# A change to a kernel

A Trainium2 kernel in Tile. Each change is traced through the code before it is run; then its result is given, and at the end why.

## The inputs

From the reference program:

~~~python
D_MODEL = 1024
BATCH = 1
SEQ = 256
DEPTH = 2
CTX_LEN = 256
GRID_W = 64
EPS = 1e-6
N_HEADS = 8
HEAD_DIM = 64
V_DIM = 2 * HEAD_DIM
Q_WIDTH = N_HEADS * 2 * HEAD_DIM
K_WIDTH = N_HEADS * 2 * HEAD_DIM
V_WIDTH = N_HEADS * V_DIM
ATTN_WIDTH = V_WIDTH
Q_BLOCK = 128
ROPE_THETA = 10000.0
AXIS_DIM = HEAD_DIM // 2
ROPE_PAIRS = AXIS_DIM // 2
POOL_WINDOWS = (2, 4, 8, 16)
POOL_GROUPS = len(POOL_WINDOWS)
POOL_WIDTH = 512
POOL_GROUP_DIM = POOL_WIDTH // POOL_GROUPS
N_BRANCHES = 2
OFF_POOL = 0
OFF_Q = OFF_POOL + POOL_WIDTH
OFF_K = OFF_Q + Q_WIDTH
OFF_V = OFF_K + K_WIDTH
OFF_G = OFF_V + V_WIDTH
IN_WIDTH = OFF_G + N_BRANCHES * D_MODEL
D_FF = 2752
N_EXPERTS = 8
TOP_K = 2
D_FF_EXPERT = 1408
N_DENSE = (DEPTH + 1) // 2
N_MOE = DEPTH // 2
kernel_name = "hybrid_pool_diffattn_moe_dit"
_drawn_inputs = setup_inputs
def setup_inputs(seed: int = 0) -> dict:
    key = jax.random.key(seed)
    ks = iter(jax.random.split(key, 32))
    def nrm(shape, scale):
        return jax.random.normal(next(ks), shape, jnp.float32) * scale
    D = D_MODEL
    return {
        "x": nrm((BATCH, SEQ, D), 1.0),
        "c": nrm((BATCH, D), 1.0),
        "ctx": nrm((BATCH, CTX_LEN, D), 1.0),
        "c_ctx": nrm((D,), 1.0),
        "w_mod": nrm((DEPTH, D, 6 * D), 0.5 * D ** -0.5),
        "b_mod": nrm((DEPTH, 6 * D), 0.02),
        "norm1_g": 1.0 + nrm((DEPTH, D), 0.02),
        "norm2_g": 1.0 + nrm((DEPTH, D), 0.02),
        "w_in": nrm((DEPTH, D, IN_WIDTH), D ** -0.5),
        "pool_w": nrm((DEPTH, POOL_GROUPS, POOL_GROUP_DIM, POOL_GROUP_DIM), POOL_GROUP_DIM ** -0.5),
        "pool_scale": 1.0 + nrm((DEPTH, POOL_WIDTH), 0.1),
        "lam_q1": nrm((DEPTH, HEAD_DIM), 0.1),
        "lam_k1": nrm((DEPTH, HEAD_DIM), 0.1),
        "lam_q2": nrm((DEPTH, HEAD_DIM), 0.1),
        "lam_k2": nrm((DEPTH, HEAD_DIM), 0.1),
        "subln_g": 1.0 + nrm((DEPTH, V_DIM), 0.02),
        "w_pool_proj": nrm((DEPTH, POOL_WIDTH, D), POOL_WIDTH ** -0.5),
        "w_attn_proj": nrm((DEPTH, ATTN_WIDTH, D), ATTN_WIDTH ** -0.5),
        "w_out": nrm((DEPTH, D, D), D ** -0.5),
        "ffn_w1": nrm((N_DENSE, D, D_FF), D ** -0.5),
        "ffn_w3": nrm((N_DENSE, D, D_FF), D ** -0.5),
        "ffn_w2": nrm((N_DENSE, D_FF, D), D_FF ** -0.5),
        "router_w": nrm((N_MOE, D, N_EXPERTS), D ** -0.5),
        "moe_w1": nrm((N_MOE, N_EXPERTS, D, D_FF_EXPERT), D ** -0.5),
        "moe_w3": nrm((N_MOE, N_EXPERTS, D, D_FF_EXPERT), D ** -0.5),
        "moe_w2": nrm((N_MOE, N_EXPERTS, D_FF_EXPERT, D), D_FF_EXPERT ** -0.5),
        "final_g": 1.0 + nrm((D,), 0.02),
    }
def setup_inputs(seed=0):
    import zlib
    import numpy as np
    out = dict(_drawn_inputs(seed))
    spreads = {}
    factors = {'norm1_g': 5.57,
     'norm2_g': 3.097,
     'lam_q1': 5.113,
     'lam_k1': 5.009,
     'lam_q2': 5.644,
     'lam_k2': 5.085,
     'subln_g': 7.727,
     'final_g': 2.796}
    for name, (base, spread) in spreads.items():
        noise = np.random.default_rng([zlib.crc32(name.encode()), seed]).standard_normal(out[name].shape)
        drawn = base * np.exp(spread * noise) if base else spread * noise
        out[name] = __import__('jax').numpy.asarray(drawn.astype(out[name].dtype))
    for name, factor in factors.items():
        out[name] = (out[name] * factor).astype(out[name].dtype)
    return out
~~~

## The kernel

This version passes the check below. Parts that the changes do not touch are left out, as marked.

~~~python
import math
from contextlib import ExitStack
import numpy as np
import concourse.bass as bass
import concourse.tile as tile
from concourse import mybir
F32 = mybir.dt.float32
F32R = mybir.dt.float32r
I32 = mybir.dt.int32
BF = mybir.dt.bfloat16
AF = mybir.ActivationFunctionType
OP = mybir.AluOpType
AX = mybir.AxisListType
PSUM = bass.MemoryType.PSUM
D, T, NT, KD = 1024, 256, 512, 8
NH, HD, PW, GRID = 8, 64, 512, 64
DFF, NE, DFE = 2752, 8, 1408
# ... lines 18 to 20 left out
MOE_COLS = ((0, 512), (512, 512), (1024, 384))
SHUF = [(j + 16) % 32 for j in range(32)]
C_BMOD, C_G1, C_G2, C_PS, C_SUB, C_LAM, C_L = 0, 48, 56, 64, 68, 69, 73
C_FIN, C_EPS, C_N = 2 * C_L, 2 * C_L + 8, 2 * C_L + 9
K_COS, K_SIN, K_ID, K_TRI, K_INV, K_IOTA, K_LT, K_N = 0, 256, 512, 640, 768, 1792, 2048, 2112
def lam_init(l):
    return 0.8 - 0.6 * math.exp(-0.3 * l)
def constants():
# ... lines 29 to 32 left out
    axis, half, pair = d // 32, (d % 32) // 16, d % 16
# ... lines 34 to 47 left out
class Stream:
    def __init__(self):
        self.parts, self.at, self.n = [], {}, 0
    def add(self, key, a):
        if a is not None:
            self.parts.append(np.ascontiguousarray(a, dtype=a.dtype).reshape(128, -1))
            n = self.parts[-1].shape[1]
            self.at[key] = (self.n, n)
            self.n += 128 * n
    def flat(self):
        return np.concatenate([p.ravel() for p in self.parts])
def blk(w):
# ... lines 60 to 68 stand in the diff
        u, q, kk, v, g = np.split(w, [512, 1536, 2560, 3584], axis=1)
        for j in range(0, 4, 2):
            s.add(("u", l, j), np.stack([blk(u[:, (j + a) * 128:(j + a + 1) * 128]) for a in (0, 1)], 1))
        for h in range(NH):
            c = slice(h * 128, (h + 1) * 128)
            s.add(("qk", l, h), np.stack([blk(q[:, c]), blk(kk[:, c])], 1))
# ... lines 75 to 97 left out
        for nm, ww in (("m1", i["moe_w1"][0, e]), ("m3", i["moe_w3"][0, e])):
# ... lines 99 to 120 left out
class Kern:
    def __init__(self, tc, st, ins, out, at):
        self.tc, self.nc, self.st, self.ins, self.out, self.at = tc, tc.nc, st, ins, out, at
        self.n = 0
    def name(self, s):
        self.n += 1
        return f"{s}_{self.n}"
    def t(self, pool, shape, dt=F32, tag=None, bufs=None):
        return pool.tile(shape, dt, name=self.name(tag), tag=tag, bufs=bufs)
    def setup(self):
        nc, tc, st = self.nc, self.tc, self.st
# ... lines 132 to 146 stand in the diff
    def late_consts(self):
# ... lines 148 to 155 stand in the diff
        nc.vector.memset(self.onesD, 1.0 / D)
        self.onesH = cp.tile([128, 128], F32, name="onesH")
        nc.vector.memset(self.onesH, 1.0 / 128)
        self.ones1 = cp.tile([128, 128], F32, name="ones1")
# ... lines 160 to 162 left out
    def bank(self, tag):
        return self.t(self.ps, [128, 512], F32, tag=tag, bufs={"mm": 3, "sc": 3, "tr": 1, "o": 1}[tag])
    def anybank(self):
        self.rr = (getattr(self, "rr", -1) + 1) % 8
        return self.bank(("mm", "sc", "mm", "sc", "tr", "mm", "sc", "o")[self.rr])
    def src(self, key):
        o, n = self.at[key]
        a = self.ins["wst"]
        return bass.AP(tensor=a.tensor, offset=a.offset + o, ap=[[n, 128], [1, n]]), n
    def wload(self, key):
        nc = self.nc
        ap, n = self.src(key)
        raw = self.t(self.wp, [128, 2048], F32, tag="raw", bufs=3)
        nc.sync.dma_start(raw[:, :n], ap)
        return self.split_w(raw, n)
    def split_w(self, raw, n, step=1024):
        nc, r = self.nc, []
        for c in range(0, n, step):
            m = min(step, n - c)
            hi = self.t(self.wp, [128, 1024], F32R, tag="whi", bufs=4)
            lo = self.t(self.wp, [128, 1024], F32R, tag="wlo", bufs=4)
            nc.scalar.copy(hi[:, :m], raw[:, c:c + m])
            nc.vector.tensor_sub(lo[:, :m], raw[:, c:c + m], hi[:, :m].bitcast(F32))
            r.append((hi, lo))
        return r
    def split(self, x, hi, lo):
        self.nc.scalar.copy(hi, x)
        self.nc.vector.tensor_sub(lo, x, hi.bitcast(F32))
    def mm3(self, out, a, b, start, stop):
        mm = self.nc.tensor.matmul
        mm(out, a[0], b[0], start=start, stop=False)
        mm(out, a[0], b[1], start=False, stop=False)
        mm(out, a[1], b[0], start=False, stop=stop)
    @staticmethod
    def wb(halves, b, n=128):
        per = 1024 // n
        hi, lo = halves[b // per]
        s = slice((b % per) * n, (b % per + 1) * n)
        return hi[:, s], lo[:, s]
# ... lines 202 to 208 stand in the diff
            nc.vector.scalar_tensor_tensor(junk, raw, 1.0, self.sil[:, s], op0=OP.mult, op1=OP.mult,
                                           accum_out=self.mod[l][:, c, k, s:s + 1])
        n = 2 if ctx else 1
        nc.vector.tensor_scalar_add(self.mod[l][:, c, k, :n], self.mod[l][:, c, k, :n],
                                    self.col(l, C_BMOD + c * 8 + k))
        if c in (1, 4):
            self.nc.vector.tensor_scalar(self.modA[:, l, c // 4, k, :n], self.mod[l][:, c, k, :n], 1.0,
                                         self.col(l, (C_G1, C_G2)[c // 4] + k), op0=OP.add, op1=OP.mult)
    def lam(self):
        nc = self.nc
        for l in range(2):
            p = self.t(self.cp, [128, 2], F32, tag="lamp", bufs=2)
            o = l * C_L + C_LAM
            nc.vector.tensor_mul(p, self.vec[:, o:o + 2], self.vec[:, o + 2:o + 4])
            b = self.bank("o")
            nc.tensor.matmul(b[:, :2], self.ones1, p, start=True, stop=True)
            e = self.t(self.cp, [128, 2], F32, tag="lame", bufs=2)
            nc.scalar.activation(e, b[:, :2], AF.Exp)
# ... lines 227 to 260 stand in the diff
        per, r = 512 // n, []
        for i in range(0, count, per):
# ... lines 263 to 286 stand in the diff
        nc.sync.dma_start(inv, self.ins["cst"][:, K_INV:K_INV + 4 * T])
        pwr = self.t(pool, [128, 512], F32, tag="pwr", bufs=1)
        nc.sync.dma_start(pwr, self.src(("pw", l))[0])
        pwh = self.t(pool, [128, 512], F32R, tag="pwh", bufs=1)
# ... lines 291 to 295 left out
        for g in range(4):
# ... lines 297 to 317 left out
            self.split(m.rearrange("p s t -> p (s t)"), mh, ml)
            if g == 0:
                self.split(pwr, pwh, pwl)
            b = self.bank("sc")
            c = slice(g * 128, (g + 1) * 128)
# ... lines 323 to 338 stand in the diff
        return hi, lo
# ... lines 340 to 368 stand in the diff
        bo = self.bank("o")
        for s in range(nq // T):
            k0, nk = (0, NT) if s == 0 else (T, T)
            kt0, nkt = k0 // 128, nk // 128
            aT = (self.t(pool, [128, nkt, T], F32R, tag=f"aTh{s}", bufs=1),
                  self.t(pool, [128, nkt, T], F32R, tag=f"aTl{s}", bufs=1))
            for qt in range(2):
                c0 = s * T + qt * 128
                sm = self.t(pool, [128, 8], F32, tag="sm", bufs=4)
                es, bs = [], []
                for m in range(2):
                    r = slice(64 * m, 64 * m + 64)
# ... lines 381 to 390 stand in the diff
                nc.vector.tensor_mul(sm[:, 7:8], sm[:, 7:8], self.lamc[:, l, 1:2])
                a = self.t(pool, [128, 512], F32, tag="a", bufs=2)
                nc.scalar.activation(a[:, :nk], es[0][:, :nk], AF.Copy, scale=sm[:, 6:7])
                nc.vector.scalar_tensor_tensor(a[:, :nk], es[1][:, :nk], sm[:, 7:8], a[:, :nk],
                                               op0=OP.mult, op1=OP.add)
                bt = self.bank("tr")
                for kt in range(nkt):
                    nc.tensor.transpose(bt[:, kt * 128:(kt + 1) * 128], a[:, kt * 128:(kt + 1) * 128], self.ident)
                c = slice(qt * 128, (qt + 1) * 128)
                self.split(bt[:, :nk].rearrange("p (k q) -> p k q", q=128), aT[0][:, :, c], aT[1][:, :, c])
# ... lines 401 to 411 stand in the diff
    def merge(self, pool, l, h, pool_y, attn_y, n, x_load):
        nc = self.nc
# ... lines 414 to 426 stand in the diff
                    self.split(y, *p)
                    psp.append(p)
                for y in attn_y:
# ... lines 430 to 435 stand in the diff
                self.mm3(pa[:, :n], self.wb(wa, k), asp[k], k == 0, k == KD - 1)
            pp = self.anybank()
            for k in range(4):
# ... lines 439 to 466 stand in the diff
    def ffn(self, pool, h, x, n, fill):
        nc = self.nc
        for f0, f1 in FF_GROUPS:
# ... lines 470 to 482 stand in the diff
                else:
                    s3 = self.t(pool, [64, n], F32, tag="s3", bufs=1)
                    nc.scalar.activation(s1[:64], b1[:64, :n], AF.Silu)
                    nc.scalar.copy(s3, b1[64:, :n])
                    nc.vector.tensor_mul(s1[:64], s1[:64], s3)
                    self.split(s1[:64], t[0][:64], t[1][:64])
                ts.append(t)
# ... lines 490 to 505 stand in the diff
        cst = self.ins["cst"]
        nc.sync.dma_start(tab[:, :128], cst[:, K_TRI:K_TRI + 128])
        nc.sync.dma_start(tab[:, 128:448], cst[:, K_IOTA:K_IOTA + 320])
# ... lines 509 to 521 stand in the diff
                if k % 4 == 0:
                    bt[tt] = self.bank("sc")
                nc.tensor.transpose(bt[tt][:, (k % 4) * 128:(k % 4 + 1) * 128], a, self.ident)
                if k % 4 == 3:
                    self.split(bt[tt], self.tok[0][tt][k // 4], self.tok[1][tt][k // 4])
        lg = self.t(pool, [128, 2, NE], F32, tag="lg", bufs=1)
        for tt in range(2):
# ... lines 529 to 538 left out
        sel = self.t(pool, [128, 2, NE], F32, tag="sel", bufs=1)
        nc.vector.reduce_sum(sel, g4, axis=AX.X)
        nc.vector.tensor_scalar(sel, sel, 1.5, None, op0=OP.is_lt)
# ... lines 542 to 545 left out
        for tt in range(2):
# ... lines 547 to 551 left out
        for tt in range(2):
            nc.vector.tensor_scalar(gw[:, tt], gt[:, tt], mx[:, tt, 3:4], None, op0=OP.mult)
        self.gate = [self.t(pool, [128, 2, NE], F32R, tag=f"gate{i}", bufs=1) for i in range(2)]
# ... lines 555 to 558 left out
        nc.tensor.matmul(bp[:, NE:2 * NE], tri, sel[:, 1], start=False, stop=True)
        nc.tensor.matmul(bp[:, 2 * NE:3 * NE], self.ones1, sel[:, 0], start=True, stop=False)
        nc.tensor.matmul(bp[:, 2 * NE:3 * NE], self.ones1, sel[:, 1], start=False, stop=True)
        self.place = self.t(pool, [128, 2, NE], F32, tag="place", bufs=1)
        nc.vector.scalar_tensor_tensor(self.place, bp[:, :2 * NE].rearrange("p (t e) -> p t e", t=2), 1.0, sel,
                                       op0=OP.add, op1=OP.mult)
# ... lines 565 to 647 stand in the diff
            for ff in range(f, min(f + 2, 11)):
                hi, lo = w[ff - f]
                for i in range(2):
                    c = slice(i * 512, (i + 1) * 512)
                    self.mm3(bo[i], (tT[0][:, ff], tT[1][:, ff]), (hi[:, c], lo[:, c]), ff == 0, ff == 10)
        og = [[self.page(512, F32R) for _ in range(2)] for _ in range(2)]
        for i in range(2):
            o = self.t(pool, [128, 512], F32, tag="mt", bufs=2)
# ... lines 656 to 661 stand in the diff
        self.setup()
        self.ones()
        fillers = []
# ... lines 665 to 669 left out
        def fill(n):
            for _ in range(n):
                f = next(fillers, None)
                if f:
                    self.mod_tile(*f)
        with tc.tile_pool(name="start", bufs=1) as sp:
            x = []
# ... lines 677 to 691 stand in the diff
                x = []
                with tc.issue_after(after.ins):
                    for k in range(KD):
                        x.append(self.page())
                        nc.scalar.dma_start(x[k], xin[:, k])
# ... lines 697 to 726 stand in the diff
                                               op0=OP.mult, op1=OP.mult)
                nc.sync.dma_start(self.out[:, k], o)
def kernel(**inputs):
    import concourse.bacc as _bacc
    from concourse.bass_utils import run_bass_kernel_spmd as _run
    i = {k: np.asarray(v) for k, v in inputs.items()}
    st = lay_out(i)
    xx = np.concatenate([i["x"][0], i["ctx"][0]], 0)
# ... lines 735 to 740 stand in the diff
        "cst": constants(),
        "router": np.ascontiguousarray(i["router_w"][0].reshape(KD, 128, NE).transpose(1, 0, 2)),
    }
# ... lines 744 to 751 left out
~~~

## The check

Each version is built for the chip and then run in the instruction-level simulator with its race detector on. The run must end, and the outputs must be finite and agree with the reference within bounds. A version can fail by a data race, a semaphore race, a deadlock, NaN or inf, wrong values, a read of memory that it has not written, or a refusal by the build. The simulator fills memory that was never written with NaN and refuses most reads of bytes that still belong to an earlier tile. Tile gives a tile its slot at its first write; tiles of one tag take their slots in the order in which the code first writes them, while other ready work may be reordered; a deadlock over slots is found when the kernel is built. The race detector takes semaphore waits and drains, with what follows from them, as order. Queue order serves between TensorE's matmuls and transposes, except in the row-tile case below; on another engine it does not order a compute instruction's write after an earlier compute instruction's read, whatever the distance. It also counts as data races, when nothing orders them, two engines on one PSUM bank and 32-partition quadrant, reads included; two matmuls from different row tiles of one tiling mode into one bank and quadrant; and two Pool instructions in which different Q7 cores both read or both write the same 16 partitions, the cores being counted from each operand's start partition. A wait on an engine's compute instruction covers its earlier compute instructions. Most reads of SBUF or PSUM bytes last written under another tensor's name are refused, padding included.

## Change 1, to the kernel above

~~~diff
--- before.py
+++ after.py
@@ -60,9 +60,13 @@
     return w.reshape(-1, 128, w.shape[1]).transpose(1, 0, 2)
 def lay_out(i):
     s = Stream()
+    wm = i["w_mod"][0][:, :2 * D].reshape(D, 2, 4, 256).transpose(0, 2, 1, 3).reshape(D, 4, 512)
+    for g in range(4):
+        for kh in (0, 4):
+            s.add(("mod0", g, kh), blk(wm[:, g])[:, kh:kh + 4])
     for l in range(2):
         wm = i["w_mod"][l].T.reshape(6, KD, 128, D)
-        for c in range(6):
+        for c in range(2 - 2 * l, 6):
             for k in range(KD):
                 s.add(("mod", l, c, k), wm[c, k])
         w = i["w_in"][l]
@@ -132,15 +136,21 @@
         self.cp = st.enter_context(tc.tile_pool(name="consts", bufs=1))
         self.wp = st.enter_context(tc.tile_pool(name="weights", bufs=1))
         self.pg = st.enter_context(tc.tile_pool(name="pages", bufs=1))
+        self.np = st.enter_context(tc.tile_pool(name="norm", bufs=1))
         self.ps = st.enter_context(tc.tile_pool(name="psum", bufs=1, space=PSUM))
         cp = self.cp
+        self.silc = cp.tile([128, KD, 2], F32, name="silc")
+        nc.sync.dma_start(self.silc, self.ins["cc"])
+        self.vec = cp.tile([128, C_N], F32, name="vec")
+        nc.sync.dma_start(self.vec, self.ins["vec"])
+        nc.scalar.activation(self.silc, self.silc, AF.Silu)
         self.sil = cp.tile([128, 2, D], F32, name="sil")
         for j, n in enumerate(("c", "c_ctx")):
             a = self.ins[n]
-            nc.sync.dma_start(self.sil[:, j], bass.AP(tensor=a.tensor, offset=a.offset, ap=[[0, 128], [1, D]]))
-        self.vec = cp.tile([128, C_N], F32, name="vec")
-        nc.sync.dma_start(self.vec, self.ins["vec"])
+            nc.gpsimd.dma_start(self.sil[:, j], bass.AP(tensor=a.tensor, offset=a.offset, ap=[[0, 128], [1, D]]))
         nc.scalar.activation(self.sil, self.sil, AF.Silu)
+        self.ident = cp.tile([128, 128], F32, name="ident")
+        nc.gpsimd.dma_start(self.ident, self.ins["cst"][:, K_ID:K_ID + 128])
         self.mod = [cp.tile([128, 6, KD, 2], F32, name=f"mod{l}") for l in range(2)]
         self.modA = cp.tile([128, 2, 2, KD, 2], F32, name="modA")
         self.lamc = cp.tile([128, 2, 4], F32, name="lamc")
@@ -148,8 +158,6 @@
         nc, cp = self.nc, self.cp
         self.rot = cp.tile([128, 512], F32, name="rot")
         nc.sync.dma_start(self.rot, self.ins["cst"][:, K_COS:K_COS + 512])
-        self.ident = cp.tile([128, 128], F32, name="ident")
-        nc.sync.dma_start(self.ident, self.ins["cst"][:, K_ID:K_ID + 128])
     def ones(self):
         nc, cp = self.nc, self.cp
         self.onesD = cp.tile([128, 128], F32, name="onesD")
@@ -202,7 +210,7 @@
     def mod_tile(self, l, c, k, ctx=True):
         nc = self.nc
         ap, n = self.src(("mod", l, c, k))
-        raw = self.t(self.wp, [128, D], F32, tag="mraw", bufs=3)
+        raw = self.t(self.wp, [128, D], F32, tag="mraw", bufs=2)
         nc.sync.dma_start(raw, ap)
         for s in range(2 if ctx else 1):
             junk = self.t(self.wp, [128, D], BF, tag="junk", bufs=1)
@@ -227,34 +235,56 @@
             nc.vector.tensor_sub(self.lamc[:, l, 0:1], e[:, 1:2], e[:, 0:1])
             nc.vector.tensor_scalar(self.lamc[:, l, 1:2], self.lamc[:, l, 0:1], -lam_init(l), None, op0=OP.add)
             nc.vector.tensor_scalar(self.lamc[:, l, 2:3], self.col(l, C_SUB), 1.0 - lam_init(l), None, op0=OP.mult)
-    def rstd(self, pool, x, n):
+    def mod_group(self, g):
+        nc = self.nc
+        b = self.bank("tr")
+        for kh in (0, 4):
+            ap, n = self.src(("mod0", g, kh))
+            raw = self.t(self.wp, [128, 2048], F32, tag="raw", bufs=3)
+            nc.sync.dma_start(raw, ap)
+            for k in range(4):
+                nc.tensor.matmul(b[:2], self.silc[:, kh + k], raw[:, k * 512:(k + 1) * 512],
+                                 start=kh + k == 0, stop=kh + k == KD - 1)
+        row = self.t(self.np, [2, 512], F32, tag="row", bufs=1)
+        nc.scalar.copy(row, b[:2])
+        bt = self.bank("o")
+        for j in range(4):
+            nc.tensor.transpose(bt[:, 2 * j:2 * j + 2], row[:, j * 128:(j + 1) * 128], self.ident[:2, :2])
+        k = 2 * g
+        bv = bt[:, :8].rearrange("p (c k s) -> p c k s", c=2, k=2)
+        for c in range(2):
+            o = C_BMOD + c * 8 + k
+            nc.vector.tensor_add(self.mod[0][:, c, k:k + 2], bv[:, c],
+                                 self.vec[:, o:o + 2, None].to_broadcast([128, 2, 2]))
+        nc.vector.scalar_tensor_tensor(self.modA[:, 0, 0, k:k + 2], self.mod[0][:, 1, k:k + 2], 1.0,
+                                       self.vec[:, C_G1 + k:C_G1 + k + 2, None].to_broadcast([128, 2, 2]),
+                                       op0=OP.add, op1=OP.mult)
+    def tables(self):
+        self.tc.keep_in_program_order(self.nc.scalar.preload_act_table_set("natural_log_exp_and_others"))
+    def rstd(self, x):
         nc = self.nc
         acc = None
         b = self.bank("o")
         for k in range(KD):
-            sq = self.t(pool, [128, n], F32, tag="sq", bufs=2)
+            sq = self.t(self.np, [128, T], F32, tag="sq", bufs=2)
             nc.scalar.activation(sq, x[k], AF.Square)
             if k == KD - 1:
-                nc.tensor.matmul(b[:, :n], self.onesD, acc, start=True, stop=False)
-                nc.tensor.matmul(b[:, :n], self.onesD, sq, start=False, stop=True)
+                nc.tensor.matmul(b[:, :T], self.onesD, acc, start=True, stop=False)
+                nc.tensor.matmul(b[:, :T], self.onesD, sq, start=False, stop=True)
             elif acc is None:
                 acc = sq
             else:
-                a2 = self.t(pool, [128, n], F32, tag="acc", bufs=2)
+                a2 = self.t(self.np, [128, T], F32, tag="acc", bufs=2)
                 nc.vector.tensor_add(a2, acc, sq)
                 acc = a2
-        r = self.t(pool, [128, n], F32, tag="rstd", bufs=1)
-        nc.scalar.activation(r, b[:, :n], AF.Ln, bias=self.vec[:, C_EPS:C_EPS + 1])
+        r = self.t(self.np, [128, T], F32, tag="rstd", bufs=2)
+        nc.scalar.activation(r, b[:, :T], AF.Ln, bias=self.vec[:, C_EPS:C_EPS + 1])
         nc.scalar.activation(r, r, AF.Exp, scale=-0.5)
         return r
-    def norm_tile(self, pool, x, r, l, which, k, n, out):
-        nc = self.nc
-        xn = self.t(pool, [128, n], F32, tag="xn", bufs=2)
-        nc.vector.tensor_mul(xn, x, r)
-        for s in range(n // T):
-            c = slice(s * T, (s + 1) * T)
-            nc.scalar.activation(out[:, c], xn[:, c], AF.Identity, scale=self.modA[:, l, which, k, s:s + 1],
-                                 bias=self.mod[l][:, 3 * which, k, s:s + 1])
+    def scaled(self, x, gain, r):
+        u = self.t(self.np, [128, T], F32, tag="u", bufs=3)
+        self.nc.vector.scalar_tensor_tensor(u, x, gain, r, op0=OP.mult, op1=OP.mult)
+        return u
     def page(self, n=512, dt=F32):
         return self.t(self.pg, [128, n], dt, tag="pg", bufs=28)
     def half_pages(self, n, count):
@@ -263,24 +293,28 @@
             p = self.page()
             r += [p[:, j * n:(j + 1) * n] for j in range(per)]
         return r
-    def modulated(self, pool, x, l, which, n, before=None):
-        r = self.rstd(pool, x, n)
-        h = []
+    def modulated(self, x, l, which, before=None):
+        nc = self.nc
+        r = [self.rstd([xk[:, s * T:(s + 1) * T] for xk in x]) for s in range(2)]
+        h = [(self.page(NT, F32R), self.page(NT, F32R)) for _ in range(KD)]
         for k in range(KD):
             if before:
                 before(k)
-            hf = self.t(pool, [128, n], F32, tag="hf", bufs=2)
-            self.norm_tile(pool, x[k], r, l, which, k, n, hf)
-            hi, lo = self.page(n, F32R), self.page(n, F32R)
-            self.split(hf, hi, lo)
-            h.append((hi, lo))
+        for s in range(2):
+            c = slice(s * T, (s + 1) * T)
+            for k in range(KD):
+                u = self.scaled(x[k][:, c], self.modA[:, l, which, k, s:s + 1], r[s])
+                shift = self.mod[l][:, 3 * which, k, s:s + 1]
+                hi, lo = h[k]
+                nc.scalar.activation(hi[:, c], u, AF.Identity, bias=shift)
+                nc.vector.scalar_tensor_tensor(lo[:, c], u, shift, hi[:, c].bitcast(F32), op0=OP.add, op1=OP.subtract)
         return h
     @staticmethod
     def cols(h, a, b):
         return h[0][:, a:b], h[1][:, a:b]
-    def proj(self, out, w, b0, h, n):
+    def proj(self, out, w, b0, h, n, c0=0):
         for k in range(KD):
-            self.mm3(out[:, :n], self.wb(w, b0 + k), self.cols(h[k], 0, n), k == 0, k == KD - 1)
+            self.mm3(out[:, c0:n], self.wb(w, b0 + k), self.cols(h[k], c0, n), k == 0, k == KD - 1)
     def pool_branch(self, pool, l, h, n):
         nc = self.nc
         inv = self.t(pool, [128, 4 * T], F32, tag="inv", bufs=1)
@@ -323,16 +357,20 @@
             self.mm3(b[:, :n], (pwh[:, c], pwl[:, c]), (mh, ml), True, True)
             nc.scalar.activation(out[g], b[:, :n], AF.Copy, scale=self.col(l, C_PS + g))
         return out
-    def rope(self, pool, b, n, tag, key):
+    def rope(self, pool, b, n, tag, scale):
         nc = self.nc
         f = self.t(pool, [128, 512], F32, tag="qf", bufs=2)
         sh = self.t(pool, [128, T], F32, tag="sh", bufs=2)
         nc.vector.stream_shuffle(sh, b[:, :T], SHUF)
-        nc.vector.tensor_mul(f[:, :T], b[:, :T], self.rot[:, :T])
-        nc.vector.tensor_mul(sh, sh, self.rot[:, T:])
+        if scale == 1.0:
+            nc.vector.tensor_mul(f[:, :T], b[:, :T], self.rot[:, :T])
+            nc.vector.tensor_mul(sh, sh, self.rot[:, T:])
+        else:
+            nc.vector.scalar_tensor_tensor(f[:, :T], b[:, :T], scale, self.rot[:, :T], op0=OP.mult, op1=OP.mult)
+            nc.vector.scalar_tensor_tensor(sh, sh, scale, self.rot[:, T:], op0=OP.mult, op1=OP.mult)
         nc.vector.tensor_add(f[:, :T], f[:, :T], sh)
         if n > T:
-            nc.scalar.copy(f[:, T:n], b[:, T:n])
+            nc.scalar.activation(f[:, T:n], b[:, T:n], AF.Copy, scale=scale)
         hi = self.t(pool, [128, 512], F32R, tag=tag + "h", bufs=2)
         lo = self.t(pool, [128, 512], F32R, tag=tag + "l", bufs=2)
         self.split(f[:, :n], hi[:, :n], lo[:, :n])
@@ -340,29 +378,29 @@
     def heads(self, pool, l, h, nq):
         nc = self.nc
         out = self.half_pages(nq, NH)
-        V = {}
+        V = None
         for hd in range(NH):
             if hd % 2 == 0:
                 wv = self.wload(("v", l, hd))
-                for a in range(2):
-                    V[hd + a] = (self.t(pool, [128, 4, 128], F32R, tag="vh", bufs=3),
-                                 self.t(pool, [128, 4, 128], F32R, tag="vl", bufs=3))
-                for tt in range(4):
+                V = (self.t(pool, [128, 4, 256], F32R, tag="vh", bufs=2),
+                     self.t(pool, [128, 4, 256], F32R, tag="vl", bufs=2))
+                for tt in range(0, 4, 2):
                     b = self.bank("mm")
-                    for k in range(KD):
-                        self.mm3(b[:, :T], self.cols(h[k], tt * 128, (tt + 1) * 128), self.wb(wv, k, 256),
-                                 k == 0, k == KD - 1)
-                    for a in range(2):
-                        c = slice(a * 128, (a + 1) * 128)
-                        self.split(b[:, c], V[hd + a][0][:, tt], V[hd + a][1][:, tt])
+                    for t2 in range(2):
+                        for k in range(KD):
+                            c = (tt + t2) * 128
+                            self.mm3(b[:, t2 * T:(t2 + 1) * T], self.cols(h[k], c, c + 128), self.wb(wv, k, 256),
+                                     k == 0, k == KD - 1)
+                    self.split(b.rearrange("p (t c) -> p t c", t=2), V[0][:, tt:tt + 2], V[1][:, tt:tt + 2])
             wqk = self.wload(("qk", l, hd))
             bq = self.bank("mm")
             self.proj(bq, wqk, 0, h, nq)
-            q = self.rope(pool, bq, nq, "q", hd)
+            q = self.rope(pool, bq, nq, "q", HD ** -0.5)
             bk = self.bank("mm")
             self.proj(bk, wqk, 8, h, NT)
-            k = self.rope(pool, bk, NT, "k", hd)
-            self.attend(pool, l, q, k, V[hd], nq, out[hd])
+            k = self.rope(pool, bk, NT, "k", 1.0)
+            c = slice(hd % 2 * 128, (hd % 2 + 1) * 128)
+            self.attend(pool, l, q, k, (V[0][:, :, c], V[1][:, :, c]), nq, out[hd])
         return out
     def attend(self, pool, l, q, k, v, nq, y):
         nc = self.nc
@@ -381,10 +419,9 @@
                     b = self.bank("sc")
                     self.mm3(b[:, :nk], (q[0][r, c0:c0 + 128], q[1][r, c0:c0 + 128]),
                              (k[0][r, k0:k0 + nk], k[1][r, k0:k0 + nk]), True, True)
-                    nc.vector.reduce_max(sm[:, m:m + 1], b[:, :nk], axis=AX.X)
-                    nc.vector.tensor_scalar(sm[:, 2 + m:3 + m], sm[:, m:m + 1], -0.125, None, op0=OP.mult)
+                    nc.vector.reduce_max(sm[:, m:m + 1], b[:, :nk], axis=AX.X, negate=True)
                     e = self.t(pool, [128, 512], F32, tag="e", bufs=3)
-                    nc.scalar.activation(e[:, :nk], b[:, :nk], AF.Exp, scale=0.125, bias=sm[:, 2 + m:3 + m],
+                    nc.scalar.activation(e[:, :nk], b[:, :nk], AF.Exp, bias=sm[:, m:m + 1],
                                          accum_out=sm[:, 4 + m:5 + m])
                     es.append(e)
                 nc.vector.reciprocal(sm[:, 6:8], sm[:, 4:6])
@@ -401,11 +438,11 @@
             for kt in range(nkt):
                 self.mm3(bo[:, s * T:(s + 1) * T], (v[0][:, kt0 + kt], v[1][:, kt0 + kt]),
                          (aT[0][:, kt], aT[1][:, kt]), kt == 0, kt == nkt - 1)
-        sq = self.t(pool, [128, 512], F32, tag="osq", bufs=1)
+        sq = self.t(pool, [128, 512], F32, tag="e", bufs=3)
         nc.scalar.activation(sq[:, :nq], bo[:, :nq], AF.Square)
         bm = self.bank("tr")
         nc.tensor.matmul(bm[:, :nq], self.onesH, sq[:, :nq], start=True, stop=True)
-        r = self.t(pool, [128, 512], F32, tag="ors", bufs=1)
+        r = self.t(pool, [128, 512], F32, tag="e", bufs=3)
         nc.scalar.activation(r[:, :nq], bm[:, :nq], AF.Ln, bias=self.vec[:, C_EPS:C_EPS + 1])
         nc.scalar.activation(r[:, :nq], r[:, :nq], AF.Exp, scale=-0.5)
         nc.vector.scalar_tensor_tensor(y, bo[:, :nq], self.lamc[:, l, 2:3], r[:, :nq], op0=OP.mult, op1=OP.mult)
@@ -414,13 +451,14 @@
         asp, psp = [], []
         Y = []
         wo = None
+        gates = {}
+        def gate(j):
+            wg = self.wload(("g", l, j))
+            gates[j] = [self.anybank(), self.anybank()]
+            for a in range(2):
+                self.proj(gates[j][a], wg, 8 * a, h, n)
+        gate(0)
         for j in range(KD):
-            wg = self.wload(("g", l, j))
-            bs = []
-            for a in range(2):
-                b = self.anybank()
-                self.proj(b, wg, 8 * a, h, n)
-                bs.append(b)
             if j == 0:
                 for y in pool_y:
                     p = [self.t(pool, [128, n], F32R, tag="ysp", bufs=24) for _ in range(2)]
@@ -430,6 +468,9 @@
                     p = [self.t(pool, [128, n], F32R, tag="ysp", bufs=24) for _ in range(2)]
                     self.split(y, *p)
                     asp.append(p)
+            if j + 1 < KD:
+                gate(j + 1)
+            bs = gates.pop(j)
             wa = self.wload(("ap", l, j))
             pa = self.anybank()
             for k in range(KD):
@@ -439,28 +480,33 @@
                 self.mm3(pp[:, :n], self.wb(wa, 8 + k), psp[k], k == 0, k == 3)
             sg = []
             for a, pb in ((0, pp), (1, pa)):
-                s = self.t(pool, [128, n], F32, tag="sg", bufs=4)
+                s = self.t(pool, [128, n], F32, tag="sg", bufs=2)
                 sig = nc.scalar.activation(s, bs[a][:, :n], AF.Sigmoid)
                 nc.vector.tensor_mul(s, s, pb[:, :n])
                 sg.append(s)
             nc.vector.tensor_add(sg[0], sg[0], sg[1])
-            if j < 6:
+            if n == T:
+                y = self.page(NT, F32R)
+                y = (y[:, :T], y[:, T:])
+            elif j < 6:
                 y = (self.page(n, F32R), self.page(n, F32R))
             else:
                 y = tuple(self.t(pool, [128, n], F32R, tag="y2", bufs=4) for _ in range(2))
             self.split(sg[0], *y)
             Y.append(y)
         x = x_load(sig)
-        for j in range(KD):
-            if j % 2 == 0:
-                wo = self.wload(("o", l, j))
-            b = self.anybank()
-            for k in range(KD):
-                self.mm3(b[:, :n], self.wb(wo, (j % 2) * 8 + k), Y[k], k == 0, k == KD - 1)
-            self.add_res(x[j], b, l, 2, j, n)
+        for j0 in range(0, KD, 2):
+            wo = self.wload(("o", l, j0))
+            bs = [self.anybank() for _ in range(2)]
+            for c0, c1 in ((0, n),) if j0 < 6 or n == T else ((0, T), (T, n)):
+                for j in (j0, j0 + 1):
+                    for k in range(KD):
+                        self.mm3(bs[j - j0][:, c0:c1], self.wb(wo, (j - j0) * 8 + k), self.cols(Y[k], c0, c1),
+                                 k == 0, k == KD - 1)
+                    self.add_res(x[j], bs[j - j0], l, 2, j, c0, c1)
         return x
-    def add_res(self, x, b, l, c, k, n):
-        for s in range(n // T):
+    def add_res(self, x, b, l, c, k, c0, c1):
+        for s in range(c0 // T, c1 // T):
             r = slice(s * T, (s + 1) * T)
             self.nc.vector.scalar_tensor_tensor(x[:, r], b[:, r], self.mod[l][:, c, k, s:s + 1], x[:, r],
                                                 op0=OP.mult, op1=OP.add)
@@ -470,13 +516,16 @@
             ts = []
             for f in range(f0, f1):
                 w = self.wload(("f13", f))
+                cs = ((0, T), (T, n)) if f < 2 else ((0, n),)
                 b1 = self.anybank()
-                self.proj(b1, w, 0, h, n)
+                for c0, c1 in cs:
+                    self.proj(b1, w, 0, h, c1, c0)
                 t = tuple(self.t(pool, [128, n], F32R, tag="t", bufs=20) for _ in range(2))
                 s1 = self.t(pool, [128, n], F32, tag="s1", bufs=2)
                 if f < 21:
                     b3 = self.anybank()
-                    self.proj(b3, w, 8, h, n)
+                    for c0, c1 in cs:
+                        self.proj(b3, w, 8, h, c1, c0)
                     nc.scalar.activation(s1, b1[:, :n], AF.Silu)
                     nc.vector.tensor_mul(s1, s1, b3[:, :n])
                     self.split(s1, *t)
@@ -490,16 +539,24 @@
                 fill(f)
             nf = f1 - f0
             w = {}
-            for j in range(KD):
-                b = self.anybank()
-                for f in range(nf):
-                    i = j * nf + f
-                    if i // 16 not in w:
-                        w[i // 16] = self.wload(("f2", f0, i // 16 * 16))
-                    m = 64 if f0 + f == 21 else 128
-                    a = self.wb(w[i // 16], i % 16)
-                    self.mm3(b[:, :n], (a[0][:m], a[1][:m]), (ts[f][0][:m], ts[f][1][:m]), f == 0, f == nf - 1)
-                self.add_res(x[j], b, 0, 5, j, n)
+            parts = ((range(KD), ((0, n),)),)
+            if f1 == 22:
+                parts = ((range(4), ((0, n),)), (range(4, KD), ((0, T), (T, n))))
+            for js, cs in parts:
+                bs = {}
+                for c0, c1 in cs:
+                    for j in js:
+                        if j not in bs:
+                            bs[j] = self.anybank()
+                        for f in range(nf):
+                            i = j * nf + f
+                            if i // 16 not in w:
+                                w[i // 16] = self.wload(("f2", f0, i // 16 * 16))
+                            m = 64 if f0 + f == 21 else 128
+                            a = self.wb(w[i // 16], i % 16)
+                            self.mm3(bs[j][:, c0:c1], (a[0][:m], a[1][:m]),
+                                     (ts[f][0][:m, c0:c1], ts[f][1][:m, c0:c1]), f == 0, f == nf - 1)
+                        self.add_res(x[j], bs[j], 0, 5, j, c0, c1)
     def route(self, pool, x):
         nc = self.nc
         tab = self.t(pool, [128, 448], F32, tag="tab", bufs=1)
@@ -509,13 +566,14 @@
         tri, self.iota, lt = tab[:, :128], tab[:, 128:384], tab[:, 384:448]
         rw = self.t(pool, [128, KD, NE], F32, tag="rw", bufs=1)
         nc.sync.dma_start(rw, self.ins["router"])
-        r = self.rstd(pool, x, T)
+        r = self.rstd(x)
         self.tok = [[[self.page(512, F32R) for _ in range(2)] for _ in range(2)] for _ in range(2)]
         bl = [self.bank("mm") for _ in range(2)]
         bt = {}
         for k in range(KD):
             hf = self.t(pool, [128, T], F32, tag="hf", bufs=2)
-            self.norm_tile(pool, x[k], r, 1, 1, k, T, hf)
+            u = self.scaled(x[k], self.modA[:, 1, 1, k, 0:1], r)
+            nc.scalar.activation(hf, u, AF.Identity, bias=self.mod[1][:, 3, k, 0:1])
             for tt in range(2):
                 a = hf[:, tt * 128:(tt + 1) * 128]
                 nc.tensor.matmul(bl[tt][:, :NE], a, rw[:, k], start=k == 0, stop=k == KD - 1)
@@ -565,83 +623,83 @@
         nc.vector.tensor_scalar(self.place, self.place, -1.0, None, op0=OP.add)
         self.most = self.t(pool, [128, 1], I32, tag="most", bufs=1)
         nc.vector.reduce_max(self.most, bp[:, 2 * NE:3 * NE], axis=AX.X)
-    def experts(self, pool, x, slot0):
-        nc = self.nc
-        for e in range(0, NE, 2):
-            P = self.t(pool, [128, 2, 2, 128], F32R, tag="P", bufs=2)
+    def gather(self, pool, p, slot0):
+        nc = self.nc
+        e = 2 * p
+        P = self.t(pool, [128, 2, 2, 128], F32R, tag="P", bufs=2)
+        for tt in range(2):
+            for a in range(2):
+                nc.vector.tensor_scalar(P[:, tt, a], self.iota[:, slot0:slot0 + 128],
+                                        self.place[:, tt, e + a:e + a + 1], None, op0=OP.is_equal)
+        hg = [[self.t(pool, [128, KD, 128], F32R, tag=f"hg{i}", bufs=3) for i in range(2)] for _ in range(2)]
+        for k in range(KD):
+            b = self.anybank() if p == 0 else self.bank(("o", "mm")[k % 2])
+            c = slice(k % 4 * 128, (k % 4 + 1) * 128)
+            for i in range(2):
+                for tt in range(2):
+                    nc.tensor.matmul(b[:, i * 256:(i + 1) * 256], self.tok[i][tt][k // 4][:, c],
+                                     P[:, tt].rearrange("p a s -> p (a s)"), start=tt == 0, stop=tt == 1)
+            for a in range(2):
+                nc.scalar.copy(hg[a][0][:, k], b[:, a * 128:(a + 1) * 128])
+                nc.vector.tensor_copy(hg[a][1][:, k], b[:, 256 + a * 128:256 + (a + 1) * 128])
+        PT = self.page(512, F32R).rearrange("p (a t) -> p a t", a=2)
+        bt = self.bank("tr")
+        for a in range(2):
             for tt in range(2):
+                nc.tensor.transpose(bt[:, (a * 2 + tt) * 128:(a * 2 + tt + 1) * 128],
+                                    P[:, tt, a].bitcast(F32), self.ident)
+        nc.scalar.copy(PT, bt.rearrange("p (a t) -> p a t", a=2))
+        bg = self.bank("o")
+        gs = self.t(pool, [128, 2], F32, tag="gs", bufs=2)
+        for a in range(2):
+            n = 0
+            for i in range(2):
+                for tt in range(2):
+                    nc.tensor.matmul(bg[:, a * 8:a * 8 + 8], P[:, tt, a], self.gate[i][:, tt],
+                                     start=n == 0, stop=n == 3)
+                    n += 1
+            nc.vector.tensor_copy(gs[:, a:a + 1], bg[:, a * 8 + e + a:a * 8 + e + a + 1])
+        return [(hg[a], PT[:, a], gs[:, a:a + 1]) for a in range(2)]
+    def scatter(self, x, sel, og):
+        nc = self.nc
+        for k in range(0, KD, 2):
+            b = self.bank("o")
+            for kk in (k, k + 1):
+                n = 0
                 for a in range(2):
-                    nc.vector.tensor_scalar(P[:, tt, a], self.iota[:, slot0:slot0 + 128],
-                                            self.place[:, tt, e + a:e + a + 1], None, op0=OP.is_equal)
-            hg = [self.t(pool, [128, KD, 256], F32R, tag=f"hg{i}", bufs=2) for i in range(2)]
-            for k in range(KD):
-                b = self.anybank() if e == 0 else self.bank(("o", "sc")[k % 2])
-                c = slice(k % 4 * 128, (k % 4 + 1) * 128)
-                for i in range(2):
-                    for tt in range(2):
-                        nc.tensor.matmul(b[:, i * 256:(i + 1) * 256], self.tok[i][tt][k // 4][:, c],
-                                         P[:, tt].rearrange("p a s -> p (a s)"), start=tt == 0, stop=tt == 1)
-                nc.scalar.copy(hg[0][:, k], b[:, :256])
-                nc.vector.tensor_copy(hg[1][:, k], b[:, 256:])
-            PT = self.t(pool, [128, 2, 256], F32R, tag="PT", bufs=2)
-            bt = self.bank("tr")
-            for a in range(2):
-                for tt in range(2):
-                    nc.tensor.transpose(bt[:, (a * 2 + tt) * 128:(a * 2 + tt + 1) * 128],
-                                        P[:, tt, a].bitcast(F32), self.ident)
-            nc.scalar.copy(PT, bt.rearrange("p (a t) -> p a t", a=2))
-            bg = self.bank("o")
-            gs = self.t(pool, [128, 2], F32, tag="gs", bufs=2)
-            for a in range(2):
-                n = 0
-                for i in range(2):
-                    for tt in range(2):
-                        nc.tensor.matmul(bg[:, a * 8:a * 8 + 8], P[:, tt, a], self.gate[i][:, tt],
+                    for i in range(2):
+                        nc.tensor.matmul(b[:, (kk - k) * T:(kk - k + 1) * T],
+                                         og[a][i][kk // 4][:, kk % 4 * 128:(kk % 4 + 1) * 128], sel[a][1],
                                          start=n == 0, stop=n == 3)
                         n += 1
-            for a in range(2):
-                nc.vector.tensor_copy(gs[:, a:a + 1], bg[:, a * 8 + e + a:a * 8 + e + a + 1])
-            og = []
-            for a in range(2):
-                og.append(self.expert(pool, e + a, hg, a, gs[:, a:a + 1]))
-            for k in range(0, KD, 2):
-                b = self.bank("o")
-                for kk in (k, k + 1):
-                    n = 0
-                    for a in range(2):
-                        for i in range(2):
-                            nc.tensor.matmul(b[:, (kk - k) * T:(kk - k + 1) * T],
-                                             og[a][i][kk // 4][:, kk % 4 * 128:(kk % 4 + 1) * 128], PT[:, a],
-                                             start=n == 0, stop=n == 3)
-                            n += 1
-                    self.add_res(x[kk], b[:, (kk - k) * T:(kk - k + 1) * T], 1, 5, kk, T)
-    def expert(self, pool, e, hg, a, gcol):
-        nc = self.nc
-        s0 = slice(a * 128, (a + 1) * 128)
-        tT = [self.t(pool, [128, 11, 128], F32R, tag=f"tT{i}", bufs=1) for i in range(2)]
-        for c0, cn in MOE_COLS:
-            bs = []
-            for nm in ("m1", "m3"):
-                b = self.bank("mm")
-                for kh in (0, 4):
-                    ap, n = self.src((nm, e, c0, kh))
-                    raw = self.t(self.wp, [128, 2048], F32, tag="raw", bufs=3)
-                    nc.sync.dma_start(raw[:, :n], ap)
-                    w = self.split_w(raw, n, 2 * cn)
-                    for k in range(4):
-                        hi, lo = w[k // 2]
-                        c = slice((k % 2) * cn, (k % 2 + 1) * cn)
-                        self.mm3(b[:, :cn], (hg[0][:, kh + k, s0], hg[1][:, kh + k, s0]), (hi[:, c], lo[:, c]),
-                                 kh + k == 0, kh + k == KD - 1)
-                bs.append(b)
-            t = self.t(pool, [128, 512], F32, tag="mt", bufs=2)
-            nc.scalar.activation(t[:, :cn], bs[0][:, :cn], AF.Silu)
-            nc.vector.tensor_mul(t[:, :cn], t[:, :cn], bs[1][:, :cn])
-            bt = self.bank("tr")
-            for c in range(0, cn, 128):
-                nc.tensor.transpose(bt[:, c:c + 128], t[:, c:c + 128], self.ident)
-            f = slice(c0 // 128, (c0 + cn) // 128)
-            self.split(bt[:, :cn].rearrange("p (f s) -> p f s", s=128), tT[0][:, f], tT[1][:, f])
+                self.add_res(x[kk], b[:, (kk - k) * T:(kk - k + 1) * T], 1, 5, kk, 0, T)
+    def hidden(self, pool, e, hg, tT, ci):
+        nc = self.nc
+        c0, cn = MOE_COLS[ci]
+        bs = []
+        for nm in ("m1", "m3"):
+            b = self.bank("mm")
+            for kh in (0, 4):
+                ap, n = self.src((nm, e, c0, kh))
+                raw = self.t(self.wp, [128, 2048], F32, tag="raw", bufs=3)
+                nc.sync.dma_start(raw[:, :n], ap)
+                w = self.split_w(raw, n, 2 * cn)
+                for k in range(4):
+                    hi, lo = w[k // 2]
+                    c = slice((k % 2) * cn, (k % 2 + 1) * cn)
+                    self.mm3(b[:, :cn], (hg[0][:, kh + k], hg[1][:, kh + k]), (hi[:, c], lo[:, c]),
+                             kh + k == 0, kh + k == KD - 1)
+            bs.append(b)
+        t = self.t(pool, [128, 512], F32, tag="mt", bufs=2)
+        nc.scalar.activation(t[:, :cn], bs[0][:, :cn], AF.Silu)
+        nc.vector.tensor_mul(t[:, :cn], t[:, :cn], bs[1][:, :cn])
+        bt = self.bank("tr")
+        for c in range(0, cn, 128):
+            nc.tensor.transpose(bt[:, c:c + 128], t[:, c:c + 128], self.ident)
+        f = slice(c0 // 128, (c0 + cn) // 128)
+        self.split(bt[:, :cn].rearrange("p (f s) -> p f s", s=128), tT[0][:, f], tT[1][:, f])
+    def project(self, pool, e, tT, gcol):
+        nc = self.nc
         bo = [self.bank("sc") for _ in range(2)]
         for f in range(0, 11, 2):
             w = self.wload(("m2", e, f))
@@ -656,6 +714,27 @@
             nc.scalar.activation(o, bo[i], AF.Copy, scale=gcol)
             self.split(o, og[0][i], og[1][i])
         return og
+    def experts(self, pool, x, slot0):
+        sel = {}
+        og = {}
+        tTs = {}
+        def hidden(e, ci):
+            if e < NE:
+                if ci == 0:
+                    tTs[e] = [self.t(pool, [128, 11, 128], F32R, tag=f"tT{i}", bufs=2) for i in range(2)]
+                self.hidden(pool, e, sel[e // 2][e % 2][0], tTs[e], ci)
+        sel[0] = self.gather(pool, 0, slot0)
+        for ci in range(3):
+            hidden(0, ci)
+        for e in range(NE):
+            hidden(e + 1, 0)
+            og[e] = self.project(pool, e, tTs[e], sel[e // 2][e % 2][2])
+            if e % 2 == 0 and e + 2 < NE:
+                sel[e // 2 + 1] = self.gather(pool, e // 2 + 1, slot0)
+            hidden(e + 1, 1)
+            hidden(e + 1, 2)
+            if e % 2 == 1:
+                self.scatter(x, sel[e // 2], [og[e - 1], og[e]])
     def run(self):
         nc, tc = self.nc, self.tc
         xin = self.ins["xT"]
@@ -677,15 +756,12 @@
             for k in range(KD):
                 x.append(self.t(sp, [128, NT], F32, tag="x0", bufs=KD))
                 nc.sync.dma_start(x[k], xin[:, k])
-            def before(k):
-                self.mod_tile(0, 0, k)
-                self.mod_tile(0, 1, k)
-            h = self.modulated(sp, x, 0, 0, NT, before)
+            self.tables()
+            h = self.modulated(x, 0, 0, lambda k: None if k % 2 else self.mod_group(k // 2))
             self.late_consts()
             self.lam()
             py = self.pool_branch(sp, 0, h, NT)
         with tc.tile_pool(name="heads0", bufs=1) as hp:
-            self.fill = fill
             ay = self.heads(hp, 0, h, NT)
         with tc.tile_pool(name="merge0", bufs=1) as mp:
             def x_load(after):
@@ -697,30 +773,34 @@
                 return x
             fill(8)
             x = self.merge(mp, 0, h, py, ay, NT, x_load)
+        fill(16)
+        self.tables()
+        h = self.modulated(x, 0, 1)
+        fill(8)
         with tc.tile_pool(name="ffn", bufs=1) as fp:
-            fill(16)
-            h = self.modulated(fp, x, 0, 1, NT)
-            fill(8)
             self.ffn(fp, h, x, NT, lambda f: fill(2 if f < 18 else 3))
-        with tc.tile_pool(name="pool1", bufs=1) as sp:
-            fill(99)
-            xl = self.half_pages(T, KD)
-            for k in range(KD):
-                nc.scalar.copy(xl[k], x[k][:, :T])
-            h = self.modulated(sp, x, 1, 0, NT)
-            py = self.pool_branch(sp, 1, h, T)
+        fill(99)
+        self.tables()
+        h = self.modulated(x, 1, 0)
+        xl = self.half_pages(T, KD)
+        for k in range(KD):
+            nc.scalar.copy(xl[k], x[k][:, :T])
         with tc.tile_pool(name="heads1", bufs=1) as hp:
             ay = self.heads(hp, 1, h, T)
+        with tc.tile_pool(name="pool1", bufs=1) as sp:
+            py = self.pool_branch(sp, 1, h, T)
         with tc.tile_pool(name="merge1", bufs=1) as mp:
             self.merge(mp, 1, h, py, ay, T, lambda after: xl)
         with tc.tile_pool(name="moe", bufs=1) as ep:
+            self.tables()
             self.route(ep, xl)
             self.experts(ep, xl, 0)
             most = nc.values_load(self.most[:1, :1], min_val=0, max_val=T)
             with tc.If(most > 128):
                 self.experts(ep, xl, 128)
         with tc.tile_pool(name="fin", bufs=1) as ep:
-            r = self.rstd(ep, xl, T)
+            self.tables()
+            r = self.rstd(xl)
             for k in range(KD):
                 o = self.t(ep, [128, T], F32, tag="fo", bufs=3)
                 nc.vector.scalar_tensor_tensor(o, xl[k], self.vec[:, C_FIN + k:C_FIN + k + 1], r,
@@ -735,6 +815,7 @@
     arrays = {
         "wst": st.flat(),
         "xT": np.ascontiguousarray(xx.reshape(NT, KD, 128).transpose(2, 1, 0)),
+        "cc": np.ascontiguousarray(np.stack([i["c"].reshape(KD, 128).T, i["c_ctx"].reshape(KD, 128).T], 2)),
         "c": np.ascontiguousarray(i["c"].reshape(1, D)),
         "c_ctx": np.ascontiguousarray(i["c_ctx"].reshape(1, D)),
         "vec": vectors(i),
~~~

### Trace

1. The diff, hunk by hunk.
 - `lay_out`: new `("mod0", g, kh)` blocks; layer 0 drops `("mod", 0, 0/1, k)`.
 - `setup`: pool `norm`, tile `silc` from new input `cc`; `sil` and `ident` loaded on the gpsimd queue.
 - `mod_tile`: `mraw` 3 to 2. New `mod_group`: tags `raw`, `row`, banks `tr` and `o`. New `tables`.
 - `rstd`, `scaled`, `modulated`: halves of T columns, tags `sq`, `acc`, `rstd`, `u`.
 - `proj`: column start `c0`. `rope`: scale. `heads`: one V pair [128,4,256], bufs 2. `attend`: negated max, `osq`/`ors` folded into tag `e`.
 - `merge`: gates one step ahead, `sg` 4 to 2, Y on half pages for n == T, column-split output. `add_res`: column range. `ffn`: split columns.
 - Experts: rebuilt as `gather`, `hidden`, `project`, `scatter`; `hg` per expert with bufs 3, `tT` bufs 2, PT on a page.
 - `run`: order of phases; `cc` added to the arrays.

2. Does the new modulation layout match its reads? Columns 0..2047 become (D,2,4,256), then (D,4,512): group g has column c*256 + r, with k = 2g + r//128. `blk(...)[:, kh:kh+4]` gives 4*512 = 2048 per partition, the full `raw` tile. The matmul writes `b[:2]`, K = 128, M = 2, N = 512, with start at kh+k = 0 and stop at 7. `row` holds [2,512]; transpose j puts [128,2] at columns 2j, and j = 2c + kk, which is "(c k s)". For g = 3, k = 6 and bias columns c*8+6..7: in range. The bias add has one PSUM input and one SBUF input. `modA[:, 0, 0, k:k+2]` gets (mod+1)*g1, as `mod_tile` would. `ident` is written in `setup`, before `mod_group`; `cc` is (128,8,2), equal to `silc`. Layer 0 keeps keys c = 2..5. The filler list is left out; the counts 8+16+8+(18*2+4*3) = 80 equal 4*8 + 6*8. Closed.

3. Is anything in `modulated` read too early? All four groups run in the first loop, before the second reads `modA` for every k. Both `rstd` results live at once, and the tag has bufs 2. In `rstd`, acc = sq0 at k = 0, then `acc` alternates between two slots while each `sq` is released by its add; at k = 7 one of each remains. The low half is (u + shift) - hi, where hi is the rounded u + shift, so hi + lo rebuilds the value. Halves s = 0 and 1 write disjoint columns and together fill all 512.

4. Pages, 28 slots. Layer 0: h 16, `py` taken as 4 (its allocation is left out), `ay` 8: 28. In `merge` the splits at j = 0 free 12, and Y for j < 6 takes 12. x's 8 come once the last gate, issued in j = 6, has read h. Layer 1: x 8 + h 16 + `xl` 4 = 28; x then leaves; `ay` 4 and `py` 2 bring 26; those 6 go at j = 0, and Y takes 8: 16+4+8 = 28. Experts: `tok` 8, `xl` 4, PT at most 2, og 8 at most before `scatter`: 22. Fits.

5. Do the early gates tie up the banks? Calls to `anybank` run g0 0,1; g1 2,3; pa0 4, pp0 5; g2 6,7; pa1 8. At step j the live span is calls 4j-2 to 4j+5, eight consecutive entries, and any eight consecutive entries take exactly 3 mm, 3 sc, 1 tr, 1 o. Call 8 reuses the tag position of g0, whose sigmoid came in j = 0. For j = 7 no further gate is issued. `sg` has two tiles a step, both finished at the split. No cycle.

6. PSUM accumulation under column splits. In V, t2 = 1 starts in the bank that t2 = 0 filled; the Trainium skill's PSUM page says `first_mm` clears bits, not data, so a finished group stays whole. The same holds for `proj` with c0, the output projection and `bg`, where each group stops before the next starts. DVE reads of one half against PE writes of the other in a bank are ordered by Tile's bank tracking.

7. Could the `ffn` tail hold too many weights? For j = 4..7 the second column pass rereads `w`, with four `whi`/`wlo` slots, or two loads. Last-group sizes: nf = 4 needs blocks 16..31, one load; nf = 6 needs 24..47, two; nf = 8 needs 32..63, two; nf = 7 needs 28..55, three loads but only four halves. `FF_GROUPS` is left out, so no failure follows from the printed lines. The four `bs` banks are distinct.

8. Attention. Scores now carry 0.125 in q, so exp(b - max) equals the old exp(0.125b - 0.125max); the context half of q also passes through `scale`. `sm` columns 2 and 3 are no longer read. Tag `e` holds at most sq and r beyond already finished tiles: 3 slots suffice. V tiles change only at even heads, with both columns sliced from the same pair.

9. Expert pipeline. Gather 0 takes two `hg` slots per tag. At e = 0, `gather(1)` needs two more: one free, one from expert 0, whose three `hidden` calls are done; expert 1 keeps its own. At e = 2 the same holds with expert 3; at e = 6 no gather follows. `hidden(e+1, 0)` allocates the second `tT` while `project(e)` reads the first; at e = 1, tT[2] takes the slot of tT[0], already projected. `gs` 2: pair p is last read at odd e, before gather p+2. `mm` carries `hidden` and `gather`, which do not overlap in code order; `sc` carries `bo`. At e = 7 `hidden(8)` is skipped.

10. Space in the heads phase, bytes per partition. Heads: V 16384, qf 4096, sh 2048, q/k 16384, aT 12288, sm 128, e 6144, a 4096 = 61568. Pages 57344. Weights 24576+32768+8192+2048 = 67584. Consts: sil 8192, vec 640, silc 64, ident 512, mod 768, modA 256, lamc/lamp/lame 160, rot 2048, ones 1536 = 14176. Norm: 2048*3 + 3072 + 2048 = 11264. Total 211936, against 208 KiB = 212992: 1056 remain by the SBUF page's approximate figure. `merge0` needs 49152+4096+8192 = 61440, slightly less. The experts' named large tiles come to 4096+24576+22528+4096+1792+256+2048 = 59392, leaving about 3 KiB for small tiles, some of them left out.

11. Weighing. No race, slot cycle or unwritten read follows from the printed lines. The riskiest new access is the second read of `w` in the `ffn` tail, closed for a last group of at most 8 tiles, but resting on an unseen constant; the narrow space comes next. The builder's new calls (`negate=True`, `preload_act_table_set`) look like ordinary use. The forecast is a pass.

Verdict before the run: it passes the check (chance of passing: 79 in 100).

### Result

The version passed the check.

## Why change 1 passed

A near version deadlocked:

~~~text
DeadlockException: Deadlock detected!
Tile pg_1941_9923 (needed by I-9925, InstTensorCopy from kernel.py::197) is waiting for a slot of tag 'pg' of pool 'pages' (bufs=28); all of that tag's slots are held by pg_1416_7183, pg_1417_7184, pg_1418_7185, pg_1419_7186, pg_1420_7187, pg_1421_7188, pg_1422_7189, pg_1423_7190, pg_1424_7191, pg_1425_7192, pg_1426_7193, pg_1427_7194, pg_1428_7195, pg_1429_7196, pg_1430_7197, pg_1431_7198, pg_1448_7263, pg_1449_7264, pg_1450_7265, pg_1451_7266, pg_1869_9447, pg_1870_9448, pg_1887_9566, pg_1888_9567, pg_1905_9685, pg_1906_9686, pg_1923_9804, pg_1924_9805.
[cut]
~~~

From that version to this one:

~~~diff
--- before.py
+++ after.py
@@ -486,5 +486,8 @@
                 sg.append(s)
             nc.vector.tensor_add(sg[0], sg[0], sg[1])
-            if j < 6:
+            if n == T:
+                y = self.page(NT, F32R)
+                y = (y[:, :T], y[:, T:])
+            elif j < 6:
                 y = (self.page(n, F32R), self.page(n, F32R))
             else:
~~~

The deciding place is tag `pg` (28 slots) in layer 1's `merge`. There h holds 16 pages until its last reader, `gate(7)`, called in j = 6, and `xl` holds 4 for the residual. That leaves 8 for Y. The branch `if n == T: y = self.page(NT, F32R)` with `y = (y[:, :T], y[:, T:])` puts high and low parts in one page, so eight Y take 8: 16 + 4 + 8 = 28.

The near version took two pages per Y for j < 6. Its message lists 28 holders: a run of 16 (likely h), a run of 4 (likely `xl`) and four pairs (likely Y of j = 0 to 3). The refused tile is then the first page of j = 4, needed by an `InstTensorCopy`, likely the `scalar.copy` in `split`. Full demand would be 16 + 4 + 12 = 32.

Nothing could free a page. The waiting split holds j = 4's `sg[0]`; with `sg` at two slots, j = 5's first sigmoid can take the slot that `sg[1]` left after the add, but its second waits, so `gate(5)`'s second bank stays taken. `gate(7)`'s second bank comes to the same tag position, so it likely waits too, and h is not released.

The rule, a tag's slots taken at first write in code order, comes from the check's text; the message names the tag. Layer 0 keeps pairs: 16 + 12 = 28, before x is loaded.

On a chip. No chip run of this version is shown, and a pass in the simulator leaves that open.

The trace in hindsight. Step 4 decided it: its layer 1 count, 16+4+8 = 28, is the one the near version's message bears out, with four pairs where this version has eight single pages. Step 11 nevertheless ranked the `ffn` tail and the space total as riskiest and passed over this exact fit.

Step 4's page counts for `py` and step 7's group size rested on left-out lines, and step 11 guessed at `negate=True` and `preload_act_table_set`. The pass settles, for the build and the simulator, that the `ffn` weights do not lock, that the heads phase with about 900 bytes to spare fits, and that both calls are accepted.

To carry over. When a merge loop writes its outputs to the page tag that still holds the loop's inputs, count for each layer the pages held until the last reader of h plus every Y page, including a residual such as `xl` that is already resident.
